# A change to a kernel

A Trainium2 kernel in raw Bass. Each change is traced through the code before it is run; then its result is given, and at the end why.

## The inputs

From the reference program:

~~~python
D_MODEL = 2048
BATCH = 1
SEQ = 256
DEPTH = 1
HEAD_DIM = 128
N_HEADS = D_MODEL // HEAD_DIM
N_HEADS_DIL = (3 * N_HEADS) // 8
N_HEADS_NSA = N_HEADS - N_HEADS_DIL
NSA_KV_GROUPS = 2
NSA_GROUP = N_HEADS_NSA // NSA_KV_GROUPS
N_NSA_BRANCHES = 3
DIL_PAIRS = ((128, 1), (512, 4), (2048, 16))
CMP_BLOCK = 32
CMP_STRIDE = 16
CMP_HIDDEN = 256
SEL_BLOCK = 64
N_SELECT = 16
NSA_WINDOW = 512
D_FF = 5632
ROPE_THETA = 10000.0
QBLK = 128
LN_EPS = 1e-5
NEG = -1e30
FORCE_BONUS = 1e4
D_DIL = N_HEADS_DIL * HEAD_DIM
D_NSA = N_HEADS_NSA * HEAD_DIM
KV_W = NSA_KV_GROUPS * HEAD_DIM
IN_COLS = 3 * D_DIL + D_NSA + 6 * KV_W + N_HEADS_NSA * N_NSA_BRANCHES
kernel_name = "hybrid_dilated_nsa_macaron_deepnorm"
_drawn_inputs = setup_inputs
def setup_inputs(seed: int = 0) -> dict:
    key = jax.random.key(seed)
    ks = jax.random.split(key, 24)
    beta = (8.0 * DEPTH) ** -0.25
    nrm = jax.random.normal
    f32 = jnp.float32
    return {
        "x": nrm(ks[0], (BATCH, SEQ, D_MODEL), f32),
        "positions": jnp.broadcast_to(jnp.arange(SEQ, dtype=jnp.int32), (BATCH, SEQ)),
        "ln1_g": 1.0 + 0.02 * nrm(ks[1], (DEPTH, D_MODEL), f32),
        "ln1_b": 0.02 * nrm(ks[2], (DEPTH, D_MODEL), f32),
        "ffn1_w1": nrm(ks[3], (DEPTH, D_MODEL, D_FF), f32) * D_MODEL ** -0.5,
        "ffn1_w3": nrm(ks[4], (DEPTH, D_MODEL, D_FF), f32) * D_MODEL ** -0.5,
        "ffn1_w2": nrm(ks[5], (DEPTH, D_FF, D_MODEL), f32) * D_FF ** -0.5 * beta,
        "w_in": nrm(ks[6], (DEPTH, D_MODEL, IN_COLS), f32) * D_MODEL ** -0.5,
        "gate_b": 0.1 * nrm(ks[7], (DEPTH, N_HEADS_NSA * N_NSA_BRANCHES), f32),
        "cmp_pe": 0.1 * nrm(ks[8], (DEPTH, 2, CMP_BLOCK, HEAD_DIM), f32),
        "cmp_w1": nrm(ks[9], (DEPTH, 2, CMP_BLOCK * HEAD_DIM, CMP_HIDDEN), f32) * (CMP_BLOCK * HEAD_DIM) ** -0.5,
        "cmp_b1": 0.02 * nrm(ks[10], (DEPTH, 2, CMP_HIDDEN), f32),
        "cmp_w2": nrm(ks[11], (DEPTH, 2, CMP_HIDDEN, HEAD_DIM), f32) * CMP_HIDDEN ** -0.5,
        "cmp_b2": 0.02 * nrm(ks[12], (DEPTH, 2, HEAD_DIM), f32),
        "w_out": nrm(ks[13], (DEPTH, D_MODEL, D_MODEL), f32) * D_MODEL ** -0.5 * beta,
        "ln2_g": 1.0 + 0.02 * nrm(ks[14], (DEPTH, D_MODEL), f32),
        "ln2_b": 0.02 * nrm(ks[15], (DEPTH, D_MODEL), f32),
        "ffn2_w1": nrm(ks[16], (DEPTH, D_MODEL, D_FF), f32) * D_MODEL ** -0.5,
        "ffn2_w3": nrm(ks[17], (DEPTH, D_MODEL, D_FF), f32) * D_MODEL ** -0.5,
        "ffn2_w2": nrm(ks[18], (DEPTH, D_FF, D_MODEL), f32) * D_FF ** -0.5 * beta,
        "ln3_g": 1.0 + 0.02 * nrm(ks[19], (DEPTH, D_MODEL), f32),
        "ln3_b": 0.02 * nrm(ks[20], (DEPTH, D_MODEL), f32),
    }
def setup_inputs(seed=0):
    import zlib
    import numpy as np
    out = dict(_drawn_inputs(seed))
    spreads = {}
    factors = {'ln1_g': 2.674,
     'gate_b': 8.0,
     'cmp_pe': 5.36,
     'cmp_b1': 36.083,
     'cmp_b2': 29.485,
     'ln2_g': 2.756,
     'ln2_b': 2.716,
     'ln3_g': 8.485,
     'ln3_b': 8.364,
     'ln1_b': 4.588}
    for name, (base, spread) in spreads.items():
        noise = np.random.default_rng([zlib.crc32(name.encode()), seed]).standard_normal(out[name].shape)
        drawn = base * np.exp(spread * noise) if base else spread * noise
        out[name] = jnp.asarray(drawn.astype(out[name].dtype))
    for name, factor in factors.items():
        out[name] = (out[name] * factor).astype(out[name].dtype)
    return out
~~~

## The kernel

This version passes the check below. Parts that the changes do not touch are left out, as marked.

~~~python
from contextlib import ExitStack
import concourse.bass as bass
from concourse import mybir
F32 = mybir.dt.float32
F32R = mybir.dt.float32r
I32 = mybir.dt.int32
ALU = mybir.AluOpType
ACT = mybir.ActivationFunctionType
AX = mybir.AxisListType
P = 128
SEQ = 256
NT = SEQ // P
DM = 2048
KT = DM // P
DFF = 5632
FT = DFF // P
HD = 128
N_DIL = 6
N_NSA = 10
KV_GROUPS = 2
NSA_GROUP = N_NSA // KV_GROUPS
N_BRANCH = 3
N_GATE = N_NSA * N_BRANCH
CMP_BLOCK = 32
CMP_STRIDE = 16
CMP_HIDDEN = 256
N_CMP = (SEQ - CMP_BLOCK) // CMP_STRIDE + 1
ROWS_CMP = KV_GROUPS * N_CMP
IN_COLS = 5150
GATE_COL = IN_COLS - N_GATE
SCALE = float(HD) ** -0.5
# ... lines 32 to 34 left out
BN = 512
# ... lines 36 to 54 left out
PROJ_FROM = [3584, 4096, 4608, 2048, 2560, 3072, 0, 512, 1024, 1536]
COL_KC, COL_VC, COL_KS, COL_VS, COL_KW, COL_VW = range(0, 1536, 256)
COL_VA_TAIL, COL_QN, COL_QA, COL_KA, COL_VA = 1536, 1792, 3072, 3840, 4608
# ... lines 58 to 78 stand in the diff
    base = (nc.sbuf_base + 63) // 64 * 64
    def at(name, shape, dt, offset):
        return nc.alloc_sbuf_tensor_at(name, shape, dt, offset=base + offset)
    o = 0
    resid = at("resid", [P, NT, DM], F32, o)
    o += NT * DM * 4
    xT_hi = at("xT_hi", [P, KT, SEQ], F32R, o)
# ... lines 86 to 98 left out
    w_lo = at("w_lo", [P, SPLITS, BK, BN], F32R, o)
    o += SPLITS * BK * BN * 4
    SMALL = o
    silu = at("silu", [P, NT, UP_COLS], F32, o)
    gated = at("gated", [P, NT, UP_COLS], F32, o + 2048)
    turned_f32 = at("turned_f32", [P, 2, BN], F32, o)
    dmask = at("dmask", [P, SEQ], F32, o)
# ... lines 106 to 114 stand in the diff
    o += 512
    vecs = at("vecs", [P, P], F32, o)
    vecsT = at("vecsT", [P, P], F32, o + 512)
    o += 1024
    cos_t = at("cos_t", [P, NT, HD // 2], F32, o)
    sin_t = at("sin_t", [P, NT, HD // 2], F32, o + 512)
# ... lines 121 to 125 left out
    mv = at("mv", [P, NT, 2], F32, o)
    std = at("std", [P, NT], F32, o + 32)
    rstd = at("rstd", [P, NT], F32, o + 64)
# ... lines 129 to 135 left out
    proj = at("proj", [P, NT, PROJ_COLS], F32, o)
    o += NT * PROJ_COLS * 4
    FREE = o
# ... lines 139 to 150 left out
    flat = at("flat", [P, CMP_BLOCK, ROWS_CMP], F32, FREE)
    bc1 = at("bc1", [P, 2, BC], F32, o)
    rt = at("rt", [P, 2, 2, 2, HD // 2], F32, o)
    hid_sum = at("hid_sum", [ROWS_CMP, 2, CMP_HIDDEN], F32, o + 2048)
    gatesT = at("gatesT", [N_GATE, SEQ], F32, o + 4096)
    flat_now_hi = at("flat_now_hi", [P, CMP_K, ROWS_CMP], F32R, FREE + 24576)
    flat_now_lo = at("flat_now_lo", [P, CMP_K, ROWS_CMP], F32R, FREE + 24576 + 1024)
# ... lines 158 to 171 stand in the diff
    cpr = at("cpr", [P, NT, N_NSA, N_CMP], F32, o + 2432)
    cst = at("cst", [P, 4, NT, N_NSA], F32, o + 3648)
    o += 3968
    hidT = at("hidT", [P, 2, 2, ROWS_CMP], F32, o)
    o += 512
    kcT = at("kcT", [P, KV_GROUPS, N_CMP], F32, o)
# ... lines 178 to 186 stand in the diff
    bc2 = at("bc2", [P, 2, BC], F32, LN_BC2)
    pos_i = at("pos_i", [P, NT + 2], I32, HT)
    pos_f = at("pos_f", [P, NT + 2], F32, HT + 32)
    invf_bc = at("invf_bc", [P, HD // 2], F32, HT + 64)
    ang = at("ang", [P, 3, HD // 2], F32, HT + 1024)
    turns = at("turns", [P, 3, HD // 2], F32, HT + 2048)
    red = at("red", [P, 2, 3, HD // 2], F32, HT + 3072)
    b1rows = at("b1rows", [4, P], F32, HT + 5120)
    with ExitStack() as ctx:
        bank = [ctx.enter_context(nc.psum_tensor(f"bank{i}", [P, 512], F32)) for i in range(8)]
        def sem(name):
            return ctx.enter_context(nc.semaphore(name))
        stage_full = [sem(f"stage_full{s}") for s in range(STAGES)]
        hi_ready, lo_ready, block_used = sem("hi_ready"), sem("lo_ready"), sem("block_used")
        x_loaded = [sem(f"x_loaded{q}") for q in range(4)]
        vecs_loaded, pos_loaded = sem("vecs_loaded"), sem("pos_loaded")
        attn_loaded, wg_loaded, bc_loaded = sem("attn_loaded"), sem("wg_loaded"), sem("bc_loaded")
        cstage_full, cw2_loaded, ln3_loaded = sem("cstage_full"), sem("cw2_loaded"), sem("ln3_loaded")
        out_stored = sem("out_stored")
        ident_ready, vecs_turned, vecs_ready = sem("ident_ready"), sem("vecs_turned"), sem("vecs_ready")
        pos_step, red_ready, trig_ready = sem("pos_step"), sem("red_ready"), sem("trig_ready")
        in_turned, in_full, in_hi, in_ready = sem("in_turned"), sem("in_full"), sem("in_hi"), sem("in_ready")
        stat_step, aggr_ready, std_ready, rstd_ready, z_ready = (
            sem("stat_step"), sem("aggr_ready"), sem("std_ready"), sem("rstd_ready"), sem("z_ready"))
        resid_step, resid_ready = sem("resid_step"), sem("resid_ready")
        silu_ready, gated_ready, hid_turned, hT_hi_ready, hT_ready = (
            sem("silu_ready"), sem("gated_ready"), sem("hid_turned"), sem("hT_hi_ready"), sem("hT_ready"))
        down_added, out_added = sem("down_added"), sem("out_added")
        proj_copied_a, proj_copied_v, wg_hi_ready, wg_ready = (
            sem("proj_copied_a"), sem("proj_copied_v"), sem("wg_hi_ready"), sem("wg_ready"))
        gate_summed, gatesT_ready, gates_turned, gates_ready = (
            sem("gate_summed"), sem("gatesT_ready"), sem("gates_turned"), sem("gates_ready"))
        tok_turned, tok_copied, flat_step, flat_ready = (
            sem("tok_turned"), sem("tok_copied"), sem("flat_step"), sem("flat_ready"))
        c_hi_ready, c_lo_ready, c_used, hid_added = (
            sem("c_hi_ready"), sem("c_lo_ready"), sem("c_used"), sem("hid_added"))
        rope_step, roped = sem("rope_step"), sem("roped")
        qk_turned, qk_even, qk_odd = sem("qk_turned"), sem("qk_even"), sem("qk_odd")
        sums_turned, hidT_ready, kvc_summed, kvc_step, kvc_ready = (
            sem("sums_turned"), sem("hidT_ready"), sem("kvc_summed"), sem("kvc_step"), sem("kvc_ready"))
        kc_turned, kcT_ready, cmp_scored, cmp_step, cmp_shifted, cmp_exp, cmp_ready = (
            sem("kc_turned"), sem("kcT_ready"), sem("cmp_scored"), sem("cmp_step"), sem("cmp_shifted"),
            sem("cmp_exp"), sem("cmp_ready"))
# ... lines 230 to 245 stand in the diff
        @block.sync
        def _(sp):
            def slot_free(q, s):
# ... lines 249 to 290 left out
            for q in range(4):
                for t in range(NT):
                    sp.wait_ge(final_ready[t], q + 1)
                    sp.dma_start(out[0, t * P:(t + 1) * P, q * BN:(q + 1) * BN],
                                 resid[:, t, q * BN:(q + 1) * BN]).then_inc(out_stored, 16)
            sp.wait_ge(out_stored, 16 * 4 * NT)
        @block.tensor
        def _(pe):
# ... lines 299 to 302 left out
            def split_block(accs, src, q, s, kt, n, first, last):
                pe.wait_ge(lo_ready, 4 * q + s + 1)
                for k in range(n):
                    for t in range(NT):
                        col = slice(t * P, (t + 1) * P)
                        mm = product(accs[t][:, :], (src[0][:, kt + k, col], src[1][:, kt + k, col]),
# ... lines 309 to 313 left out
            T = bank[4]
            def turn_quarter(n0, q, src_ready):
                src_ready(q)
                for j in (2 * q, 2 * q + 1):
# ... lines 318 to 320 left out
                    for k in range(2):
                        for t in range(NT):
                            mm = pe.transpose(bank[5 + n % 2][:, k * SEQ + t * P:k * SEQ + (t + 1) * P],
                                              resid[:, t, (2 * j + k) * P:(2 * j + k + 1) * P], ident[:, :])
                    mm.then_inc(in_turned, 1)
            def turn_hidden(m):
                pe.wait_ge(gated_ready, m + 1)
                pe.wait_ge(hT_ready, m + 1)
                for f in range(UP_F):
                    for t in range(NT):
                        mm = pe.transpose(T[:, f * SEQ + t * P:f * SEQ + (t + 1) * P],
# ... lines 332 to 351 left out
            def down(q0, m0, d0):
                with pe.Fori(0, DOWN_CHUNKS // 2) as i:
# ... lines 354 to 361 left out
                    pe.wait_ge(down_added, d0 + 2 * i + 2)
# ... lines 363 to 367 left out
            pe.transpose(bank[7][:, P:P + 4], b1rows[:, :], ident[0:4, 0:4]).then_inc(vecs_turned, 1)
# ... lines 369 to 373 left out
            def compress(cb):
                pe.wait_ge(c_lo_ready, cb + 1)
                pe.wait_ge(hid_added, cb + 1)
                for k in range(CMP_K):
                    mm = product(bank[7][0:ROWS_CMP, 0:CMP_HIDDEN], (flat_now_hi[:, k, :], flat_now_lo[:, k, :]),
                                 (c_hi[:, k, :], c_lo[:, k, :]), k == 0, k == CMP_K - 1)
                mm.then_inc(c_used, 1)
            first_chunk(Q_PROJ, KT // 2, lambda q: pe.wait_ge(z_ready, q + 1))
# ... lines 382 to 384 left out
            for a in range(4):
                for t in range(NT):
                    mm = pe.transpose(bank[5 + a // 2][:, (a % 2) * SEQ + t * P:(a % 2) * SEQ + (t + 1) * P],
                                      proj[:, t, a * HD:(a + 1) * HD], ident[:, :])
            mm.then_inc(tok_turned, 1)
            split_block(B, xT, Q_PROJ + 1, 1, BK, BK, False, False)
            pe.wait_ge(wg_ready, 1)
            for k in range(KT):
                mm = product(T[0:N_GATE, 0:SEQ], (wg_hi[:, k, :], wg_lo[:, k, :]),
                             (xT_hi[:, k, :], xT_lo[:, k, :]), k == 0, k == KT - 1)
            mm.then_inc(gate_summed, 1)
# ... lines 396 to 398 left out
            for t in range(NT):
                mm = pe.transpose(T[:, SEQ + t * 32:SEQ + t * 32 + N_GATE], gatesT[:, t * P:(t + 1) * P],
                                  ident[0:N_GATE, 0:N_GATE])
            mm.then_inc(gates_turned, 1)
# ... lines 403 to 410 left out
            for a in range(4):
                mm = pe.transpose(bank[5][:, a * 32:a * 32 + ROWS_CMP],
# ... lines 413 to 471 stand in the diff
                if step == STEP_CMP_OUT:
                    pe.wait_ge(hidT_ready, 4)
                    pe.wait_ge(cw2_loaded, 32)
# ... lines 475 to 497 stand in the diff
                if step >= LAG_PV:
                    values(step - LAG_PV)
            pe.wait_ge(mix_ready, N_DIL + N_NSA)
            with pe.Fori(0, OUT_CHUNKS // 2) as i:
                for j, accs in enumerate((A, B)):
                    if j == 1:
                        pe.wait_ge(out_added, 2 * i + 1)
                    for s in range(STAGES):
                        split_block(accs, xT, Q_OUT + 2 * i + j, s, s * BK, BK, s == 0, s == STAGES - 1)
                pe.wait_ge(out_added, 2 * i + 2)
            first_chunk(Q_UP2, KT, lambda q: pe.wait_ge(z_ready, 4 + q + 1))
# ... lines 509 to 511 left out
        def _(act):
            def hi(q, s):
# ... lines 514 to 516 left out
                act.activation(w_hi[:, s % SPLITS, :, :], stage[:, s, :, :], ACT.Copy).then_inc(hi_ready, 1)
            def full_quarter(n0, q, vec):
                for j in (2 * q, 2 * q + 1):
# ... lines 520 to 527 left out
                    for k in range(2):
                        kt = 2 * j + k
                        a = act.activation(turned_f32[:, n % 2, k * SEQ:(k + 1) * SEQ],
                                           bank[5 + n % 2][:, k * SEQ:(k + 1) * SEQ], ACT.Identity,
                                           scale=vecsT[:, vec + kt:vec + kt + 1],
                                           bias=vecsT[:, vec + KT + kt:vec + KT + kt + 1])
# ... lines 534 to 577 left out
            for a, start in enumerate((0, CMP_BLOCK - CMP_STRIDE)):
                tok = positions[0, start:start + N_CMP * CMP_STRIDE].rearrange("(n c) -> n c", c=CMP_STRIDE)
                col = (0, CMP_STRIDE - 1)[a]
# ... lines 581 to 600 left out
            def compress_hi(i, j):
# ... lines 602 to 605 left out
                act.activation(c_hi[:, :, :], cstage[:, :, :], ACT.Copy).then_inc(c_hi_ready, 1)
# ... lines 607 to 644 left out
            for j in range(2):
                for half in range(2):
# ... lines 647 to 690 stand in the diff
                    hi(Q_OUT + n + b // STAGES, b % STAGES)
            std_of(1)
# ... lines 693 to 698 left out
            for q in range(4):
                piece = resid[:, 1, q * BN:(q + 1) * BN]
                act.activation(piece, piece, ACT.Identity, scale=rstd[:, 1:2], bias=nmr[:, 1:2]
                               ).then_inc(z_ready, 1)
        @block.vector
        def _(dve):
            A, B = bank[0:2], bank[2:4]
            def lo(q, s):
                dve.wait_ge(hi_ready, 4 * q + s + 1)
                dve.tensor_tensor(w_lo[:, s % SPLITS, :, :], stage[:, s, :, :], w_hi[:, s % SPLITS, :, :],
                                  ALU.subtract).then_inc(lo_ready, 1)
            def split_quarter(n0, q):
                for j in (2 * q, 2 * q + 1):
# ... lines 712 to 716 left out
                    dve.tensor_tensor(xT_lo[:, 2 * j:2 * j + 2, :], src, xT_hi[:, 2 * j:2 * j + 2, :],
                                      ALU.subtract).then_inc(in_ready, 1)
            def hidden_lo(m, f):
                dve.wait_ge(hT_hi_ready, m + 1)
                part = (slice(None), bass.ds(f, UP_F), slice(None))
                dve.tensor_tensor(hT_lo[part], bank[4][:, :].rearrange("p (f n) -> p f n", f=UP_F),
                                  hT_hi[part], ALU.subtract).then_inc(hT_ready, 1)
            def first_blocks(q, n0, vec=0, between=()):
# ... lines 725 to 730 stand in the diff
                split_quarter(n0, 2)
                lo(q, 2)
# ... lines 733 to 759 left out
            def add(accs, q_end, n, factor, added):
# ... lines 761 to 766 left out
            def stats(n, added, a0):
                cols = bass.ds(n * BN, BN)
                dve.wait_ge(added, a0 + n + 2)
                for t in range(NT):
                    a = dve.bn_stats(bn[:, t, bass.ds(n, 1), :].rearrange("p a s -> p (a s)"), resid[:, t, cols])
                a.then_inc(stat_step, 1)
            def down_step(q0, n, accs, a0, last=False):
                per = DOWN_BLOCKS // STAGES
# ... lines 775 to 783 stand in the diff
                    a = dve.bn_aggr(mv[:, t, :], bn[:, t, :, :].rearrange("p c s -> p (c s)"))
                a.then_inc(aggr_ready, 1)
                dve.wait_ge(std_ready, l + 1)
# ... lines 787 to 798 stand in the diff
                steps[0] += 1
                dve.wait_ge(pos_step, steps[0])
            for counter in (hT_ready, down_added, out_added):
# ... lines 802 to 833 left out
            def proj_step(p, accs, between=None, cmp=None):
# ... lines 835 to 839 left out
                dve.tensor_copy(proj[:, 1, bass.ds(p * BN, BN)], accs[1][:, :]).then_inc(proj_copied_v, 1)
                if cmp is not None:
# ... lines 842 to 844 left out
                    dve.tensor_tensor(hid_sum[:, j, :], bank[7][0:ROWS_CMP, 0:CMP_HIDDEN], hid_sum[:, j, :],
                                      ALU.add).then_inc(hid_added, 1)
# ... lines 847 to 869 left out
            dve.tensor_copy(gates[:, :, :], bank[4][:, SEQ:SEQ + 64].rearrange("p (t n) -> p t n", n=32)[
                :, :, 0:N_GATE]).then_inc(gates_ready, 1)
# ... lines 872 to 904 stand in the diff
                                  ).then_inc(mix_ready, 1)
            def chain(sem_, count):
# ... lines 907 to 910 left out
                return go
            def compressed_kv():
# ... lines 913 to 919 stand in the diff
                sin = cos_c[0:N_CMP, 1, :].unsqueeze(1).unsqueeze(1).broadcast_to([N_CMP, KV_GROUPS, 2, HD // 2])
                dve.tensor_tensor(crt[:, 0], k, cos, ALU.mult)
                go(dve.tensor_tensor(crt[:, 1], k, sin, ALU.mult))
                dve.tensor_tensor(k[:, :, 0, :], crt[:, 0, :, 0, :], crt[:, 1, :, 1, :], ALU.subtract)
                dve.tensor_tensor(k[:, :, 1, :], crt[:, 0, :, 1, :], crt[:, 1, :, 0, :], ALU.add
# ... lines 925 to 934 stand in the diff
                go(dve.tensor_reduce(cst[:, 0], csc[:, :, :, :], AX.X, ALU.max))
                dve.tensor_tensor(csc[:, :, :, :], csc[:, :, :, :],
                                  cst[:, 0].unsqueeze(3).broadcast_to([P, NT, N_NSA, N_CMP]), ALU.subtract
                                  ).then_inc(cmp_shifted, 1)
            def compressed_softmax_b():
                go = chain(cmp_step, [2])
                dve.wait_ge(cmp_exp, 1)
                for t in range(NT):
                    a = dve.tensor_tensor(cex[:, t], cex[:, t],
                                          cmpm[:, 1, t, :].unsqueeze(1).broadcast_to([P, N_NSA, N_CMP]), ALU.mult)
                go(a)
                go(dve.tensor_reduce(cst[:, 1], cex[:, :, :, :], AX.X, ALU.add))
                go(dve.tensor_scalar(cst[:, 2], cst[:, 1], 1e-30, None, ALU.max))
                go(dve.reciprocal(cst[:, 1], cst[:, 2]))
                go(dve.tensor_tensor(cst[:, 3], cst[:, 1],
                                     gates[:, :, :].rearrange("p t (h b) -> p t h b", b=N_BRANCH)[:, :, :, 0],
                                     ALU.mult))
                dve.tensor_tensor(cpr[:, :, :, :], cex[:, :, :, :],
# ... lines 953 to 979 stand in the diff
                    q = Q_OUT + 2 * i + j
                    lo(q, 2)
# ... lines 982 to 989 stand in the diff
            lo(Q_DOWN2, 1)
            for n in range(DOWN_CHUNKS):
                down_step(Q_DOWN2, n, (A, B)[n % 2], DOWN_CHUNKS, n == DOWN_CHUNKS - 1)
            norm(2, 12)
            dve.reciprocal(rstd[:, :], std[:, :]).then_inc(inv_ready, 1)
            dve.wait_ge(inv_ready, NU + 1)
            dve.scalar_tensor_tensor(out=nmr[:, :], in0=mv[:, :, 0], scalar=-1.0, in1=rstd[:, :],
                                     op0=ALU.mult, op1=ALU.mult).then_inc(rstd_ready, 1)
            dve.wait_ge(ln3_loaded, 32)
            for q in range(4):
                cols = slice(q * BN, (q + 1) * BN)
                piece = resid[:, 0, cols]
                dve.scalar_tensor_tensor(out=piece, in0=piece, scalar=mv[:, 0, 0:1], in1=ln3_g_bc[:, cols],
                                         op0=ALU.subtract, op1=ALU.mult).then_inc(final_step, 1)
                dve.wait_ge(z_ready, 8 + q + 1)
# ... lines 1005 to 1007 left out
                dve.scalar_tensor_tensor(out=piece, in0=piece, scalar=rstd[:, 0:1], in1=ln3_b_bc[:, cols],
                                         op0=ALU.mult, op1=ALU.add).then_inc(final_ready[0], 1)
        @block.gpsimd
        def _(pool):
            pool.memset(eps_t[:, :], EPS)
            pool.memset(ident[:, :], 0.0).then_inc(ident_ready, 1)
# ... lines 1014 to 1020 left out
            def scale_resid(g, b, bc, turned, n_before):
                pool.wait_ge(in_turned, turned)
                for q in range(DM // BC):
# ... lines 1024 to 1030 left out
                    pool.tensor_scalar(bc[:, :, :], bc[:, :, :], ALPHA, None, ALU.mult).then_inc(resid_step, 1)
# ... lines 1032 to 1049 left out
            pool.tensor_tensor(wg_lo[:, :, :], wg[:, :, :], wg_hi[:, :, :], ALU.subtract).then_inc(wg_ready, 1)
# ... lines 1051 to 1074 left out
            for p, col, heads in ROPE_RUNS:
                pool.wait_ge(proj_copied_a, p + 1)
                pool.wait_ge(proj_copied_v, p + 1)
                for t in range(NT):
                    cos = cos_t[:, t, :].unsqueeze(1).unsqueeze(1).broadcast_to([P, 2, 2, HD // 2])
                    sin = sin_t[:, t, :].unsqueeze(1).unsqueeze(1).broadcast_to([P, 2, 2, HD // 2])
                    for h in range(0, heads, 2):
# ... lines 1082 to 1085 left out
                        pool.tensor_tensor(rt[:, 1], v, sin, ALU.mult).then_inc(rope_step, 1)
                        pool.wait_ge(rope_step, 2 * n + 1)
                        pool.tensor_tensor(v[:, :, 0, :], rt[:, 0, :, 0, :], rt[:, 1, :, 1, :], ALU.subtract)
                        pool.tensor_tensor(v[:, :, 1, :], rt[:, 0, :, 1, :], rt[:, 1, :, 0, :], ALU.add
                                           ).then_inc(rope_step, 1)
                        n += 1
                pool.wait_ge(rope_step, 2 * n)
                pool.sem_inc(roped, 1)
            pool.wait_ge(c_used, CMP_BLOCKS + 1)
# ... lines 1095 to 1108 stand in the diff
            pool.dma_start(ln3_g_bc[:, :], ln3_g[0:1, :].broadcast_to([P, DM])).then_inc(ln3_loaded, 16)
            pool.dma_start(ln3_b_bc[:, :], ln3_b[0:1, :].broadcast_to([P, DM])).then_inc(ln3_loaded, 16)
            pool.wait_ge(ln3_loaded, 32)
            for q in range(4):
                piece = resid[:, 1, q * BN:(q + 1) * BN]
# ... lines 1114 to 1118 left out
def _constants():
# ... lines 1120 to 1125 left out
    dil = np.where((d >= 0) & (count > 0), np.log(np.maximum(count, 1)) / SCALE, -1e30).astype(f)
# ... lines 1127 to 1145 left out
~~~

## The check

Each version is built for the chip and then run in the instruction-level simulator with its race detector on. The run must end, and the outputs must be finite and agree with the reference within bounds. A version can fail by a data race, a semaphore race, a deadlock, NaN or inf, wrong values, a read of memory that it has not written, or a refusal by the build. The simulator fills memory that was never written with NaN and refuses most reads of bytes that still belong to an earlier tile.

## Change 1, to the kernel above

~~~diff
--- before.py
+++ after.py
@@ -58,21 +58,28 @@
 PROJ_COLS = PROJ_CHUNKS * BN
 ROPE_RUNS = [(1, COL_KS, 2), (2, COL_KW, 2), (3, COL_QN, 2), (4, 2048, 4), (5, 2560, 4),
              (6, 3072, 4), (7, 3584, 4), (8, 4096, 4)]
-TURNED = [COL_KS, COL_KS + HD, COL_KW, COL_KW + HD] + list(range(COL_QN, COL_VA, HD))
-T_KS, T_KW, T_QN, T_QA, T_KA = 0, 2, 4, 14, 20
+_DIL = [(COL_QA + h * HD, COL_KA + h * HD) for h in range(N_DIL)]
+_NSA_Q = [(COL_QN + h * HD, COL_QN + (h + 1) * HD) for h in range(0, N_NSA, 2)]
+_NSA_K = [(COL_KS, COL_KS + HD), (COL_KW, COL_KW + HD)]
+PAIRS = [_DIL[0], _DIL[1], _DIL[2], _NSA_Q[0], _DIL[3], _NSA_Q[1], _DIL[4], _NSA_Q[2], _DIL[5], _NSA_Q[3],
+         _NSA_Q[4], _NSA_K[0], _NSA_K[1]]
+PAIRS_FIRST = (0, 2)
+PAIRS_AT = {0: (2, 4), 1: (4, 6), 2: (6, 8), 3: (8, 11), 4: (11, 13)}
+T_OF = {col: i for i, col in enumerate(c for pair in PAIRS for c in pair)}
 CMP_K = 8
 CMP_BLOCKS = 2 * CMP_BLOCK // CMP_K
 TWO_PI_1, TWO_PI_2 = 6.28125, 0.0019350051879882812
 TWO_PI_3 = 6.283185307179586 - TWO_PI_1 - TWO_PI_2
 PI = 3.1415925
 MAGIC = 12582912.0
-UNITS = [(h, t, "dil") for h in range(N_DIL) for t in range(NT)]
-UNITS += [(N_DIL + h, t, b) for h in range(N_NSA) for t in range(NT) for b in ("slc", "win")]
+UNITS = [(h, "dil") for h in range(N_DIL)]
+UNITS += [(N_DIL + h, b) for h in range(N_NSA) for b in ("slc", "win")]
 NU = len(UNITS)
 HEAD_LAST = {h: max(u for u in range(NU) if UNITS[u][0] == h) for h in range(N_DIL + N_NSA)}
-LAG_TURN, LAG_PV = 4, 5
-E_RING, MASKED_RING = 6, 3
-STEP_CMP_OUT, STEP_CMP_TURN, STEP_CMP_SCORE = 1, 5, 7
+TRI = 3 * P
+LAG_TURN, LAG_PV, LAG_MIX = 2, 3, 4
+E_RING = 4
+STEP_CMP_OUT, STEP_CMP_TURN, STEP_CMP_SCORE = 1, 3, (4, 5)
 def layer(nc, x, positions, ln1_g, ln1_b, ffn1_w1, ffn1_w3, ffn1_w2, w_in, gate_b, cmp_pe, cmp_w1,
           cmp_b1, cmp_w2, cmp_b2, w_out, ln2_g, ln2_b, ffn2_w1, ffn2_w3, ffn2_w2, ln3_g, ln3_b,
           inv_freq, dil_mask, causal_mask, cmp_mask, out):
@@ -106,9 +113,9 @@
     cmask = at("cmask", [P, SEQ], F32, o + 1024)
     cmpm = at("cmpm", [P, 2, NT, N_CMP], F32, o + 2048)
     gates = at("gates", [P, NT, N_GATE], F32, o + 2304)
-    negmax = at("negmax", [P, NU], F32, o + 2912)
-    rowsum = at("rowsum", [P, NU], F32, o + 3136)
-    rinv = at("rinv", [P, NU], F32, o + 3360)
+    negmax = at("negmax", [P, NU, NT], F32, o + 2912)
+    rowsum = at("rowsum", [P, NU, NT], F32, o + 3136)
+    rinv = at("rinv", [P, NU, NT], F32, o + 3360)
     gate_bT = at("gate_bT", [N_GATE, 1], F32, o + 3584)
     o += 4096
     ident = at("ident", [P, P], F32, o)
@@ -158,14 +165,12 @@
     o += 5120
     assert o <= HT + 2 * FT * SEQ * 4
     o = FREE
-    qkT = at("qkT", [P, len(TURNED), SEQ], F32, o)
-    o += len(TURNED) * SEQ * 4
-    masked = at("masked", [P, MASKED_RING, SEQ], F32, o)
-    o += MASKED_RING * SEQ * 4
-    probs = at("probs", [P, E_RING, SEQ], F32, o)
-    o += E_RING * SEQ * 4
-    probsT = at("probsT", [P, 2, NT, P], F32, o)
-    o += 2048
+    qkT = at("qkT", [P, len(T_OF), SEQ], F32, o)
+    o += len(T_OF) * SEQ * 4
+    probs = at("probs", [P, E_RING, TRI], F32, o)
+    o += E_RING * TRI * 4
+    probsT = at("probsT", [P, 2, TRI], F32, o)
+    o += 2 * TRI * 4
     csc = at("csc", [P, NT, N_NSA, N_CMP], F32, o)
     cex = at("cex", [P, NT, N_NSA, N_CMP], F32, o + 1216)
     crt = at("crt", [N_CMP, 2, KV_GROUPS, 2, HD // 2], F32, o)
@@ -178,9 +183,8 @@
     o += 128
     cw2 = at("cw2", [P, 4, HD], F32, o)
     o += 2048
-    cprT = at("cprT", [N_CMP, 2, P], F32, o)
-    o += 1024
-    assert o <= FREE + 44032 + 2048
+    cprT = at("cprT", [N_CMP, 2, SEQ], F32, o)
+    o += 2048
     kvc = at("kvc", [N_CMP, 4, HD], F32, o)
     b2_bc = at("b2_bc", [N_CMP, 2, HD], F32, FREE + 48128)
     assert o + 2048 <= FREE + 48128
@@ -230,16 +234,17 @@
         scored, masked_ready, exp_ready, inv_ready, probs_ready = (
             sem("scored"), sem("masked_ready"), sem("exp_ready"), sem("inv_ready"),
             sem("probs_ready"))
-        probs_turned, probsT_ready, valued = (
-            sem("probs_turned"), [sem("probsT_ready0"), sem("probsT_ready1")], sem("valued"))
+        probs_turned, probsT_even, probsT_odd, valued = (
+            sem("probs_turned"), sem("probsT_even"), sem("probsT_odd"), sem("valued"))
         mix_hi_ready, mix_ready = sem("mix_hi_ready"), sem("mix_ready")
         final_step, final_g = sem("final_step"), sem("final_g")
         final_ready = [sem("final_ready0"), sem("final_ready1")]
         def flat_rows(i, j):
             return bass.ds(CMP_K * i + j * CMP_BLOCK, CMP_K)
         def taken(u):
-            t = UNITS[u][1]
-            return probsT_ready[t], sum(UNITS[v][1] == t for v in range(u + 1))
+            return (probsT_odd if u % 2 else probsT_even), u // 2 + 1
+        def pair_copied(n):
+            return (qk_odd if n % 2 else qk_even), n // 2 + 1
         block = ctx.enter_context(nc.Block())
         def rows(w, kt, n):
             return w[kt * P:(kt + n) * P, :].rearrange("(k p) n -> p k n", p=P)
@@ -413,59 +418,68 @@
                                   hid_sum[:, a // 2, (a % 2) * P:(a % 2 + 1) * P],
                                   ident[0:ROWS_CMP, 0:ROWS_CMP])
             mm.then_inc(sums_turned, 1)
-            for n in range(len(TURNED) // 2):
-                if n >= 2:
-                    pe.wait_ge(qk_odd if n % 2 else qk_even, n // 2)
-                for a in range(2):
-                    for t in range(NT):
-                        col = TURNED[2 * n + a]
-                        mm = pe.transpose(bank[6 + n % 2][:, a * SEQ + t * P:a * SEQ + (t + 1) * P],
-                                          proj[:, t, col:col + HD], ident[:, :])
-                mm.then_inc(qk_turned, 1)
-            pe.wait_ge(qk_even, 7)
-            pe.wait_ge(qk_odd, 6)
+            def turn_pairs(first, end):
+                for n in range(first, end):
+                    if n >= 2:
+                        pe.wait_ge(*pair_copied(n - 2))
+                    for a in range(2):
+                        for t in range(NT):
+                            col = PAIRS[n][a]
+                            mm = pe.transpose(bank[6 + n % 2][:, a * SEQ + t * P:a * SEQ + (t + 1) * P],
+                                              proj[:, t, col:col + HD], ident[:, :])
+                    mm.then_inc(qk_turned, 1)
+            turn_pairs(*PAIRS_FIRST)
             pe.wait_ge(gates_ready, 1)
             pe.wait_ge(proj_copied_a, PROJ_CHUNKS)
             pe.wait_ge(proj_copied_v, PROJ_CHUNKS)
-            def q_slot(h):
-                return T_QA + h if h < N_DIL else T_QN + h - N_DIL
             def scores(u):
-                h, t, br = UNITS[u]
-                k = {"dil": T_KA + h, "slc": T_KS + (h - N_DIL) // NSA_GROUP,
-                     "win": T_KW + (h - N_DIL) // NSA_GROUP}[br]
+                h, br = UNITS[u]
+                g = (h - N_DIL) // NSA_GROUP
+                q = T_OF[COL_QA + h * HD if br == "dil" else COL_QN + (h - N_DIL) * HD]
+                k = T_OF[{"dil": COL_KA + h * HD, "slc": COL_KS + g * HD, "win": COL_KW + g * HD}[br]]
+                pe.wait_ge(*pair_copied(q // 2))
+                pe.wait_ge(*pair_copied(k // 2))
                 if u >= 2:
-                    pe.wait_ge(masked_ready, u - 1)
-                n = (t + 1) * P
-                pe.matmul(bank[u % 2][:, 0:n], qkT[:, q_slot(h), t * P:(t + 1) * P], qkT[:, k, 0:n],
-                          start=True, stop=True).then_inc(scored, 1)
+                    pe.wait_ge(masked_ready, NT * (u - 1))
+                for t in range(NT):
+                    pe.matmul(bank[u % 2][:, t * P:(2 * t + 1) * P], qkT[:, q, t * P:(t + 1) * P],
+                              qkT[:, k, 0:(t + 1) * P], start=True, stop=True).then_inc(scored, 1)
             def turn_probs(u):
-                h, t, br = UNITS[u]
+                h, br = UNITS[u]
                 pe.wait_ge(probs_ready, u + 1)
                 if u >= 2:
                     pe.wait_ge(*taken(u - 2))
-                for k in range(t + 1):
-                    mm = pe.transpose(bank[2 + u % 2][:, k * P:(k + 1) * P],
-                                      probs[:, u % E_RING, k * P:(k + 1) * P], ident[:, :])
                 if br == "slc":
-                    pe.wait_ge(cmp_ready, 1)
-                    mm = pe.transpose(bank[2 + u % 2][0:N_CMP, 2 * P:3 * P], cpr[:, t, h - N_DIL, :],
-                                      ident[:, :])
+                    if h == N_DIL:
+                        pe.wait_ge(cmp_ready, 1)
+                        pe.wait_ge(*pair_copied(len(PAIRS) - 1))
+                        pe.wait_ge(*pair_copied(len(PAIRS) - 2))
+                    if h >= N_DIL + 2:
+                        pe.wait_ge(*taken(u - 4))
+                    for t in range(NT):
+                        pe.transpose(bank[6 + h % 2][0:N_CMP, t * P:(t + 1) * P], cpr[:, t, h - N_DIL, :],
+                                     ident[:, :])
+                for a in range(3):
+                    mm = pe.transpose(bank[2 + u % 2][:, a * P:(a + 1) * P],
+                                      probs[:, u % E_RING, a * P:(a + 1) * P], ident[:, :])
                 mm.then_inc(probs_turned, 1)
             def values(u):
-                h, t, br = UNITS[u]
-                if t == 0 and br != "win" and h >= 2:
+                h, br = UNITS[u]
+                if br != "win" and h >= 2:
                     pe.wait_ge(mix_ready, h - 1)
+                if br == "dil" and h == 1:
+                    pe.wait_ge(kcT_ready, 1)
                 pe.wait_ge(*taken(u))
                 g = (h - N_DIL) // NSA_GROUP
-                o = bank[4 + h % 2][:, t * P:(t + 1) * P]
+                o = bank[4 + h % 2]
                 col = {"dil": COL_VA + h * HD if h < 4 else COL_VA_TAIL + (h - 4) * HD,
                        "slc": COL_VS + g * HD, "win": COL_VW + g * HD}[br]
                 if br == "slc":
-                    pe.matmul(o, kvc[:, 2 + g, :], cprT[:, t, :], start=True, stop=False)
-                for k in range(t + 1):
-                    mm = pe.matmul(o, proj[:, k, col:col + HD], probsT[:, u % 2, k, :],
-                                   start=(br == "dil" and k == 0), stop=(br != "slc" and k == t))
-                mm.then_inc(valued, 1)
+                    pe.matmul(o[:, 0:SEQ], kvc[:, 2 + g, :], cprT[:, h % 2, :], start=True, stop=False)
+                pe.matmul(o[:, 0:SEQ], proj[:, 0, col:col + HD], probsT[:, u % 2, 0:SEQ],
+                          start=(br == "dil"), stop=(br != "slc"))
+                pe.matmul(o[:, P:SEQ], proj[:, 1, col:col + HD], probsT[:, u % 2, SEQ:TRI],
+                          start=False, stop=(br != "slc")).then_inc(valued, 1)
             for step in range(NU + LAG_PV):
                 if step < NU:
                     scores(step)
@@ -475,23 +489,27 @@
                     for a in range(4):
                         j, g = a // 2, a % 2
                         for half in range(2):
-                            mm = pe.matmul(bank[6][0:N_CMP, a * HD:(a + 1) * HD],
+                            mm = pe.matmul(bank[5][0:N_CMP, a * HD:(a + 1) * HD],
                                            hidT[:, j, half, g * N_CMP:(g + 1) * N_CMP],
                                            cw2[:, 2 * j + half, :], start=(half == 0), stop=(half == 1))
                     mm.then_inc(kvc_summed, 1)
                 if step == STEP_CMP_TURN:
                     pe.wait_ge(kvc_ready, 1)
                     for g in range(KV_GROUPS):
-                        mm = pe.transpose(bank[7][:, g * N_CMP:(g + 1) * N_CMP], kvc[:, g, :],
+                        mm = pe.transpose(bank[5][:, g * N_CMP:(g + 1) * N_CMP], kvc[:, g, :],
                                           ident[0:N_CMP, 0:N_CMP])
                     mm.then_inc(kc_turned, 1)
-                if step == STEP_CMP_SCORE:
+                if step in PAIRS_AT:
+                    turn_pairs(*PAIRS_AT[step])
+                if step in STEP_CMP_SCORE:
+                    t = STEP_CMP_SCORE.index(step)
                     pe.wait_ge(kcT_ready, 1)
-                    for t in range(NT):
-                        for h in range(N_NSA):
-                            c = (t * N_NSA + h) * N_CMP
-                            mm = pe.matmul(bank[6][:, c:c + N_CMP], qkT[:, T_QN + h, t * P:(t + 1) * P],
-                                           kcT[:, h // NSA_GROUP, :], start=True, stop=True)
+                    pe.wait_ge(*pair_copied(11))
+                    pe.wait_ge(*pair_copied(10))
+                    for h in range(N_NSA):
+                        c = (t * N_NSA + h) * N_CMP
+                        mm = pe.matmul(bank[7][:, c:c + N_CMP], qkT[:, T_OF[COL_QN + h * HD], t * P:(t + 1) * P],
+                                       kcT[:, h // NSA_GROUP, :], start=True, stop=True)
                     mm.then_inc(cmp_scored, 1)
                 if step >= LAG_TURN and step - LAG_TURN < NU:
                     turn_probs(step - LAG_TURN)
@@ -647,44 +665,43 @@
                     a = 2 * j + half
                     act.activation(hidT[:, j, half, :], bank[5][:, a * 32:a * 32 + ROWS_CMP], ACT.Gelu_apprx_tanh,
                                    bias=b1T[:, 2 * j + half:2 * j + half + 1]).then_inc(hidT_ready, 1)
-            for n in range(1, len(TURNED) // 2, 2):
-                act.wait_ge(qk_turned, n + 1)
-                act.activation(qkT[:, 2 * n:2 * n + 2, :], bank[7][:, :].rearrange("p (a n) -> p a n", a=2),
-                               ACT.Copy).then_inc(qk_odd, 1)
+            def copy_pairs(first, end):
+                for n in range(first, end):
+                    if n % 2:
+                        act.wait_ge(qk_turned, n + 1)
+                        act.activation(qkT[:, 2 * n:2 * n + 2, :],
+                                       bank[7][:, :].rearrange("p (a n) -> p a n", a=2), ACT.Copy
+                                       ).then_inc(qk_odd, 1)
             def exps(u):
-                h, t, br = UNITS[u]
-                n = (t + 1) * P
-                act.wait_ge(masked_ready, u + 1)
-                if u >= E_RING:
-                    act.wait_ge(probs_turned, u - E_RING + 1)
-                act.activation(probs[:, u % E_RING, 0:n], masked[:, u % MASKED_RING, 0:n], ACT.Exp,
-                               bias=negmax[:, u:u + 1], scale=-1.0, accum_out=rowsum[:, u:u + 1]
-                               ).then_inc(exp_ready, 1)
+                for t in range(NT):
+                    act.wait_ge(masked_ready, NT * u + t + 1)
+                    e = probs[:, u % E_RING, t * P:(2 * t + 1) * P]
+                    act.activation(e, e, ACT.Exp, bias=negmax[:, u, t:t + 1], scale=-1.0,
+                                   accum_out=rowsum[:, u, t:t + 1]).then_inc(exp_ready, 1)
             def take_turned(u):
-                h, t, br = UNITS[u]
                 act.wait_ge(probs_turned, u + 1)
                 if u >= 2:
                     act.wait_ge(valued, u - 1)
-                if br == "slc":
-                    act.activation(cprT[:, t, :], bank[2 + u % 2][0:N_CMP, 2 * P:3 * P], ACT.Copy)
-                act.activation(probsT[:, u % 2, 0:t + 1, :],
-                               bank[2 + u % 2][:, 0:(t + 1) * P].rearrange("p (k n) -> p k n", n=P), ACT.Copy
-                               ).then_inc(probsT_ready[t], 1)
+                act.activation(probsT[:, u % 2, :], bank[2 + u % 2][:, 0:TRI], ACT.Copy
+                               ).then_inc(probsT_odd, 1)
             def mix_hi(h):
                 act.wait_ge(valued, HEAD_LAST[h] + 1)
                 act.activation(xT_hi[:, h, :], bank[4 + h % 2][:, 0:SEQ], ACT.Copy).then_inc(mix_hi_ready, 1)
-            for step in range(NU + LAG_PV):
+            copy_pairs(*PAIRS_FIRST)
+            for step in range(NU + LAG_MIX):
                 if step < NU:
                     exps(step)
-                if step == STEP_CMP_SCORE + 2:
+                if step in PAIRS_AT:
+                    copy_pairs(*PAIRS_AT[step])
+                if step == STEP_CMP_SCORE[1] + 2:
                     act.wait_ge(cmp_shifted, 1)
                     act.activation(cex[:, :, :, :], csc[:, :, :, :], ACT.Exp, scale=SCALE).then_inc(cmp_exp, 1)
-                if step >= LAG_TURN and step - LAG_TURN < NU and UNITS[step - LAG_TURN][1] == 1:
+                if LAG_TURN <= step < NU + LAG_TURN and (step - LAG_TURN) % 2:
                     take_turned(step - LAG_TURN)
                 if step == NU + 1:
                     hi(Q_OUT, 1)
                 for h in HEAD_LAST:
-                    if HEAD_LAST[h] == step - LAG_PV:
+                    if HEAD_LAST[h] == step - LAG_MIX:
                         mix_hi(h)
             with act.Fori(0, OUT_CHUNKS) as n:
                 for b in range(2, STAGES + 2):
@@ -725,6 +742,9 @@
                 split_quarter(n0, 0)
                 if vec is None:
                     lo(q, 0)
+                else:
+                    normalise(2)
+                    normalise(3)
                 split_quarter(n0, 1)
                 if vec is None:
                     lo(q, 1)
@@ -775,9 +795,14 @@
                 for b in range(2, DOWN_BLOCKS + (not last)):
                     lo(q0 + per * n + b // STAGES, b % STAGES)
                 add(accs, q0 + per * (n + 1), n, 0.5, down_added)
+                stats(n, down_added, a0)
                 if not last:
                     lo(q0 + per * (n + 1), 1)
-                stats(n, down_added, a0)
+            def normalise(q):
+                for t in range(NT):
+                    piece = resid[:, t, q * BN:(q + 1) * BN]
+                    a = dve.tensor_scalar(piece, piece, mv[:, t, 0:1], rstd[:, t:t + 1], ALU.subtract, ALU.mult)
+                a.then_inc(z_ready, 1)
             def norm(l, s_end):
                 dve.wait_ge(stat_step, s_end)
                 for t in range(NT):
@@ -787,12 +812,8 @@
                 if l < 2:
                     dve.reciprocal(rstd[:, :], std[:, :]).then_inc(rstd_ready, 1)
                     dve.wait_ge(rstd_ready, l + 1)
-                    for q in range(4):
-                        for t in range(NT):
-                            piece = resid[:, t, q * BN:(q + 1) * BN]
-                            a = dve.tensor_scalar(piece, piece, mv[:, t, 0:1], rstd[:, t:t + 1],
-                                                  ALU.subtract, ALU.mult)
-                        a.then_inc(z_ready, 1)
+                    normalise(0)
+                    normalise(1)
             steps = [0]
             def step(ins):
                 ins.then_inc(pos_step, 1)
@@ -872,33 +893,35 @@
             with dve.Fori(0, (PROJ_CHUNKS - 2) // 2) as i:
                 proj_step(2 * i + 2, A, None, (i, 0))
                 proj_step(2 * i + 3, B, None, (i, 1))
-            for n in range(0, len(TURNED) // 2, 2):
-                dve.wait_ge(qk_turned, n + 1)
-                dve.tensor_copy(qkT[:, 2 * n:2 * n + 2, :], bank[6][:, :].rearrange("p (a n) -> p a n", a=2)
-                                ).then_inc(qk_even, 1)
+            def copy_pairs(first, end):
+                for n in range(first, end):
+                    if n % 2 == 0:
+                        dve.wait_ge(qk_turned, n + 1)
+                        dve.tensor_copy(qkT[:, 2 * n:2 * n + 2, :],
+                                        bank[6][:, :].rearrange("p (a n) -> p a n", a=2)).then_inc(qk_even, 1)
             def mask_scores(u):
-                h, t, br = UNITS[u]
-                n = (t + 1) * P
+                h, br = UNITS[u]
                 m = dmask if br == "dil" else cmask
-                dve.wait_ge(scored, u + 1)
-                if u >= MASKED_RING:
-                    dve.wait_ge(exp_ready, u - MASKED_RING + 1)
-                dve.tensor_tensor_reduce(masked[:, u % MASKED_RING, 0:n], bank[u % 2][:, 0:n], m[:, SEQ - n:SEQ],
-                                         -SCALE, 3e38, ALU.add, ALU.min, negmax[:, u:u + 1]
-                                         ).then_inc(masked_ready, 1)
+                if u >= E_RING:
+                    dve.wait_ge(probs_turned, u - E_RING + 1)
+                for t in range(NT):
+                    n = (t + 1) * P
+                    dve.wait_ge(scored, NT * u + t + 1)
+                    dve.tensor_tensor_reduce(probs[:, u % E_RING, t * P:(2 * t + 1) * P],
+                                             bank[u % 2][:, t * P:(2 * t + 1) * P], m[:, SEQ - n:SEQ],
+                                             -SCALE, 3e38, ALU.add, ALU.min, negmax[:, u, t:t + 1]
+                                             ).then_inc(masked_ready, 1)
             def invert(u):
-                dve.wait_ge(exp_ready, u + 1)
-                dve.reciprocal(rinv[:, u:u + 1], rowsum[:, u:u + 1]).then_inc(inv_ready, 1)
+                dve.wait_ge(exp_ready, NT * (u + 1))
+                dve.reciprocal(rinv[:, u, :], rowsum[:, u, :]).then_inc(inv_ready, 1)
             def take_turned(u):
-                h, t, br = UNITS[u]
+                h, br = UNITS[u]
                 dve.wait_ge(probs_turned, u + 1)
                 if u >= 2:
                     dve.wait_ge(valued, u - 1)
                 if br == "slc":
-                    dve.tensor_copy(cprT[:, t, :], bank[2 + u % 2][0:N_CMP, 2 * P:3 * P])
-                dve.tensor_copy(probsT[:, u % 2, 0:t + 1, :],
-                                bank[2 + u % 2][:, 0:(t + 1) * P].rearrange("p (k n) -> p k n", n=P)
-                                ).then_inc(probsT_ready[t], 1)
+                    dve.tensor_copy(cprT[:, h % 2, :], bank[6 + h % 2][0:N_CMP, 0:SEQ])
+                dve.tensor_copy(probsT[:, u % 2, :], bank[2 + u % 2][:, 0:TRI]).then_inc(probsT_even, 1)
             def mix_lo(h):
                 dve.wait_ge(mix_hi_ready, h + 1)
                 dve.tensor_tensor(xT_lo[:, h, :], bank[4 + h % 2][:, 0:SEQ], xT_hi[:, h, :], ALU.subtract
@@ -913,7 +936,7 @@
                 go = chain(kvc_step, [0])
                 dve.wait_ge(kvc_summed, 1)
                 go(dve.tensor_tensor(kvc[:, :, :].rearrange("p (j g) d -> p j g d", j=2),
-                                     bank[6][0:N_CMP, :].rearrange("p (j g d) -> p j g d", j=2, g=2),
+                                     bank[5][0:N_CMP, :].rearrange("p (j g d) -> p j g d", j=2, g=2),
                                      b2_bc[:, :, :].unsqueeze(2).broadcast_to([N_CMP, 2, KV_GROUPS, HD]), ALU.add))
                 k = kvc[:, 0:KV_GROUPS, :].rearrange("p g (x d) -> p g x d", x=2)
                 cos = cos_c[0:N_CMP, 0, :].unsqueeze(1).unsqueeze(1).broadcast_to([N_CMP, KV_GROUPS, 2, HD // 2])
@@ -925,10 +948,10 @@
                                   ).then_inc(kvc_ready, 1)
             def compressed_softmax_a():
                 go = chain(cmp_step, [0])
-                dve.wait_ge(cmp_scored, 1)
+                dve.wait_ge(cmp_scored, NT)
                 for t in range(NT):
                     a = dve.tensor_tensor(
-                        csc[:, t], bank[6][:, t * N_NSA * N_CMP:(t + 1) * N_NSA * N_CMP].rearrange(
+                        csc[:, t], bank[7][:, t * N_NSA * N_CMP:(t + 1) * N_NSA * N_CMP].rearrange(
                             "p (h n) -> p h n", n=N_CMP),
                         cmpm[:, 0, t, :].unsqueeze(1).broadcast_to([P, N_NSA, N_CMP]), ALU.add)
                 go(a)
@@ -953,27 +976,30 @@
                                   cst[:, 3].unsqueeze(3).broadcast_to([P, NT, N_NSA, N_CMP]), ALU.mult
                                   ).then_inc(cmp_ready, 1)
             dve.wait_ge(attn_loaded, 16 * 4)
-            for s in range(NU + LAG_PV):
+            copy_pairs(*PAIRS_FIRST)
+            for s in range(NU + LAG_MIX):
                 if s < NU:
                     mask_scores(s)
-                if s == STEP_CMP_OUT + 2:
+                if s in PAIRS_AT:
+                    copy_pairs(*PAIRS_AT[s])
+                if s == STEP_CMP_OUT + 1:
                     compressed_kv()
-                if s == STEP_CMP_TURN + 1:
+                if s == STEP_CMP_TURN:
                     dve.wait_ge(kc_turned, 1)
-                    dve.tensor_copy(kcT[:, :, :], bank[7][:, 0:ROWS_CMP].rearrange("p (g n) -> p g n", g=KV_GROUPS)
+                    dve.tensor_copy(kcT[:, :, :], bank[5][:, 0:ROWS_CMP].rearrange("p (g n) -> p g n", g=KV_GROUPS)
                                     ).then_inc(kcT_ready, 1)
-                if s == STEP_CMP_SCORE + 1:
+                if s == STEP_CMP_SCORE[1] + 1:
                     compressed_softmax_a()
-                if s == STEP_CMP_SCORE + 3:
-                    compressed_softmax_b()
                 if 1 <= s <= NU:
                     invert(s - 1)
-                if s >= LAG_TURN and s - LAG_TURN < NU and UNITS[s - LAG_TURN][1] == 0:
+                if s == STEP_CMP_SCORE[1] + 2:
+                    compressed_softmax_b()
+                if LAG_TURN <= s < NU + LAG_TURN and (s - LAG_TURN) % 2 == 0:
                     take_turned(s - LAG_TURN)
                 if s == NU + 1:
                     lo(Q_OUT, 1)
                 for h in HEAD_LAST:
-                    if HEAD_LAST[h] == s - LAG_PV:
+                    if HEAD_LAST[h] == s - LAG_MIX:
                         mix_lo(h)
             with dve.Fori(0, OUT_CHUNKS // 2) as i:
                 for j, accs in enumerate((A, B)):
@@ -982,8 +1008,8 @@
                     lo(q, 3)
                     lo(q + 1, 0)
                     add(accs, q + 1, 2 * i + j, 1.0, out_added)
+                    stats(2 * i + j, out_added, 0)
                     lo(q + 1, 1)
-                    stats(2 * i + j, out_added, 0)
             norm(1, 8)
             first_blocks(Q_UP2, KT)
             up(Q_UP2, UP_CHUNKS, 3)
@@ -1095,14 +1121,15 @@
             pool.dma_start(cw2[:, :, :], cmp_w2[0].rearrange("j (h p) d -> p (j h) d", p=P)).then_inc(cw2_loaded, 16)
             pool.dma_start(b2_bc[:, :, :], cmp_b2[0:1].broadcast_to([N_CMP, 2, HD])).then_inc(cw2_loaded, 16)
             pool.wait_ge(gates_ready, 1)
-            for u, (h, t, br) in enumerate(UNITS):
-                e = probs[:, u % E_RING, 0:(t + 1) * P]
+            for u, (h, br) in enumerate(UNITS):
                 pool.wait_ge(inv_ready, u + 1)
-                if br == "dil":
-                    w = pool.tensor_scalar(e, e, rinv[:, u:u + 1], None, ALU.mult)
-                else:
-                    c = (h - N_DIL) * N_BRANCH + (1 if br == "slc" else 2)
-                    w = pool.tensor_scalar(e, e, rinv[:, u:u + 1], gates[:, t, c:c + 1], ALU.mult, ALU.mult)
+                for t in range(NT):
+                    e = probs[:, u % E_RING, t * P:(2 * t + 1) * P]
+                    if br == "dil":
+                        w = pool.tensor_scalar(e, e, rinv[:, u, t:t + 1], None, ALU.mult)
+                    else:
+                        c = (h - N_DIL) * N_BRANCH + (1 if br == "slc" else 2)
+                        w = pool.tensor_scalar(e, e, rinv[:, u, t:t + 1], gates[:, t, c:c + 1], ALU.mult, ALU.mult)
                 w.then_inc(probs_ready, 1)
             scale_resid(ln2_g, ln2_b, bc2, 3 * KT // 2, DM // BC)
             pool.wait_ge(block_used, 4 * Q_DOWN2)
~~~

### Trace

1. The hunks in order.
- Constants: `PAIRS` (13 pairs, 26 slots), `PAIRS_AT`, `T_OF`; `UNITS` drops t, so NU = 6 + 20 = 26; `TRI` = 384; lags 2, 3, 4; `E_RING` = 4.
- `negmax`, `rowsum`, `rinv` become [P, NU, NT].
- `masked` goes; `probs`, `probsT`, `cprT` are reshaped; one assert goes.
- Semaphores `probsT_even`/`probsT_odd`; `taken`, `pair_copied`.
- PE: `turn_pairs` interleaved with the steps, waits `qk_even >= 7` and `qk_odd >= 6` removed; `scores` issues two matmuls into `bank[u % 2]`; `cpr` transposes move to banks 6/7; `values` writes 256 columns.
- PE: `kvc` sum and turn move to bank 5, compressed scores to bank 7 at steps 4 and 5.
- ScalarE: `copy_pairs` (odd), in-place `exps`, odd `take_turned`, `LAG_MIX`.
- VectorE: `normalise(2)` and `normalise(3)` move into `first_blocks`; `stats` moves ahead of `lo`.
- VectorE: `copy_pairs` (even), `mask_scores` per t, reads of banks 5 and 7, new step order.
- GpSimd: scaling per t.

2. Space. `negmax` needs 26 × 2 × 4 = 208 bytes against a spacing of 224. From FREE: 26624 + 6144 + 3072 = 35840; plus 3968, 512, 128, 2048, 2048 gives 44544; `kvc` ends at 46592 ≤ 48128. `cw2` lies at 40448 to 42496. What else is placed there (lines 139 to 150) is left out.

3. Scores, PE side. For u = 0, t = 0 writes `bank[0][:, 0:128]` and raises `scored` to 1; t = 1 writes `bank[0][:, 128:384]` and raises it to 2. Each matmul carries `.then_inc(scored, 1)`, and no wait stands between the two. All waits of `scores` come before the `for t` loop. Both outputs cover partitions 0 to 127.

4. Scores, VectorE side. `mask_scores(0)` at t = 0 runs `dve.wait_ge(scored, NT * u + t + 1)`, which is `scored >= 1`, and then `tensor_tensor_reduce` reads `bank[0][:, 0:128]`. Is that read ordered against the t = 1 matmul into the same bank? The value 1 is reached when the t = 0 matmul completes, so the read may start while the second matmul writes columns 128 to 384. In the other direction, PE waits on `masked_ready` only as `NT * (u - 1)` for u ≥ 2, which covers unit u − 2 and not the t = 0 read of unit u. The other wait of `mask_scores`, `probs_turned >= u - 3`, concerns unit u − 4 and is absent for u < 4. Neither access is therefore ordered with the other.

5. Do disjoint columns make this safe? The Trainium skill, page "PSUM — Partial Sum Buffer", states that two engines on one bank × quadrant at once raise `PSUM_COLLISION`, whether they touch the same bytes or disjoint columns, and that PSUM must be guarded by bank × quadrant and not by address. Here a TensorE write and a VectorE read share bank 0 on all four quadrants. Before the change each unit had one matmul per bank, fully awaited by `scored >= u + 1`. The pattern repeats in every unit: u = 13 in bank 1 waits for 27 while the second matmul gives 28; u = 25 waits for 51 against 52. This is a bank conflict from step 0 onward.

6. Reuse of the score banks across units. `scores(2)` waits `masked_ready >= 2`, both reads of unit 0; `scores(25)` waits 48, both reads of unit 23. ScalarE no longer touches these banks in `exps`, since it works in place on `probs`. Closed.

7. Pair turning. Pair n goes to `bank[6 + n % 2]` after `pair_copied(n - 2)`: n = 2 waits `qk_even >= 1`, n = 3 waits `qk_odd >= 1`, n = 12 waits `qk_even >= 6` (pair 10). Availability: unit 0 needs pair 0, unit 1 pair 1, unit 2 pair 2 (turned at step 0), unit 3 pair 4 (step 1), unit 4 pair 6 (step 2), unit 5 pair 8 (step 3); unit 6 needs pairs 3 and 11 (step 4). Every pair is turned before its `scores`. At step 3 PE waits for the copy of pair 8 before turning pair 10; VectorE copies pair 8 after `mask_scores(3)`, which needs only `scores(3)`, already issued. No cycle there.

8. Bank 5. At step 1 PE writes it after `hidT_ready >= 4`, which ends ScalarE's reads of the hidden sums. The four groups use `start=(half == 0)` one after another, each complete before the next clears the bits, so the sums are right. `compressed_kv` reads after `kvc_summed`; the turn at step 3 waits `kvc_ready`; `values(1)` at step 4 writes bank 5 after `kcT_ready >= 1`, which the copy out of bank 5 raises.

9. Bank 7, compressed scores. Step 4 turns pairs 11 and 12, then waits `pair_copied(11)`, `qk_odd >= 6`, before writing bank 7; that also covers pairs 3 to 9, and `pair_copied(10)` covers the last query pair. VectorE reads after `cmp_scored >= 2`. The `cpr` transposes for h = 6 wait `cmp_ready` and the copies of pairs 12 and 11; h = 7 writes bank 7 later in PE order, after `cmp_ready`, which follows that read through the chain.

10. Compressed softmax timing. VectorE step 6 raises `cmp_shifted`; ScalarE step 7 runs `exps(7)` first, needing `masked_ready >= 16` from `mask_scores(7)`, which precedes `compressed_softmax_b` in VectorE step 7. `cmp_ready` is needed by `turn_probs(6)` at PE step 8. `mask_scores(7)` needs `probs_turned >= 4`, from step 5. The waits can all be met.

11. `probs` ring and turned copies. Slot u % 4 is rewritten after `probs_turned >= u - 3`; `exps` follows `masked_ready`, GpSimd follows `inv_ready`, which follows `exp_ready >= 2(u + 1)`. The slc units are u = 6, 8, …, all even, so VectorE copies `cprT`; `taken(u - 4)` frees `bank[6 + h % 2]` for h ≥ 8. `valued >= u - 1` frees `probsT` and `cprT`.

12. `values` layout. `probsT` holds [keys 0, queries 0], [keys 0, queries 1], [keys 1, queries 1]. The first matmul takes columns 0:256 with `proj[:, 0]`, the second adds 256:384 into `o[:, 128:256]` with `proj[:, 1]`, which matches causality. The second matmul has `start=False` after a first one with `stop=True` for dil and win; the skill says the last-matmul flag has no effect on the written bits, so on the chip it accumulates. How the builder treats it cannot be told from the printed lines. `mix_hi` waits `valued >= HEAD_LAST + 1`; reuse waits `mix_ready >= h - 1`.

13. `normalise(2)`, `normalise(3)` run after `split_quarter(n0, 0)`, which depends on PE's quarter 0 and `z_ready >= 1`, already raised. The `z_ready` order and total of four per norm are kept. The call of `first_blocks` for `Q_PROJ` is left out. `stats` waits `added >= a0 + n + 2`, raised by the `add` just before it on the same engine.

14. Weighing. Counts, layouts and the other bank hand-overs close on printed waits, and no deadlock appears. The fault found is that of steps 4 and 5: the t = 0 read of `bank[u % 2]` has no order with the t = 1 matmul into the same bank, in every unit, first at u = 0. The bytes are disjoint, so values alone would not expose it, and a pass remains possible if only bytes are compared. The forecast is a data race by PSUM bank conflict on bank 0.

Verdict before the run: it fails with a data race (chance of passing: 22 in 100).

### Result

The version failed with a data race.

~~~text
PsumBankConflict: PSUM bank conflict (core 0): DVE READ(bank0) and the earlier PE WRITE(bank0) both use PSUM bank 0, partitions 0-31, and nothing orders them: the earlier instruction is PE instruction #4546 and engine DVE is only synchronized with PE instructions through #4545.
Prior Instruction I-2543 :  PE Matmult out=[dt.float32@bank0_set+128:[[512, 128], [1, 256]]] in=[dt.float32@qkT_101_set+256:[[6656, 128], [1, 256]], dt.float32@qkT_101_set+128:[[6656, 128], [1, 128]]] start_tensor_calc=True stop_tensor_calc=True tile_size=(128, 128) tile_position=(0, 0)  update:S[scored]++1
Current Instruction I-6084 : DVE TENSOR_TENSOR_REDUCE_ADD_MIN wait:S[scored]>=1 out=[dt.float32@probs_102_set:[[1536, 128], [1, 128]], dt.float32@negmax_66_set:[[52, 128], [1, 1]]] in=[dt.float32@bank0_set:[[512, 128], [1, 128]], dt.float32@dmask_62_set+128:[[256, 128], [1, 128]], 300000000000000000000000000000000000000, -0.08838834764831845] isa_opcode=174 verify=True op_name=TENSOR_TENSOR_REDUCE_ADD_MIN rd1_en=True subdim=0 shape=CustomDveShape.TTSS imm2=0.0 row=1 perf_max=0 stateful=False 
~~~

## Why change 1 failed

Another version passed the same check. Against the failing version:

~~~diff
--- before.py
+++ after.py
@@ -442,8 +442,9 @@
                 if u >= 2:
                     pe.wait_ge(masked_ready, NT * (u - 1))
                 for t in range(NT):
-                    pe.matmul(bank[u % 2][:, t * P:(2 * t + 1) * P], qkT[:, q, t * P:(t + 1) * P],
-                              qkT[:, k, 0:(t + 1) * P], start=True, stop=True).then_inc(scored, 1)
+                    mm = pe.matmul(bank[u % 2][:, t * P:(2 * t + 1) * P], qkT[:, q, t * P:(t + 1) * P],
+                                   qkT[:, k, 0:(t + 1) * P], start=True, stop=True)
+                mm.then_inc(scored, 1)
             def turn_probs(u):
                 h, br = UNITS[u]
                 pe.wait_ge(probs_ready, u + 1)
@@ -477,7 +478,7 @@
                 if br == "slc":
                     pe.matmul(o[:, 0:SEQ], kvc[:, 2 + g, :], cprT[:, h % 2, :], start=True, stop=False)
                 pe.matmul(o[:, 0:SEQ], proj[:, 0, col:col + HD], probsT[:, u % 2, 0:SEQ],
-                          start=(br == "dil"), stop=(br != "slc"))
+                          start=(br == "dil"), stop=False)
                 pe.matmul(o[:, P:SEQ], proj[:, 1, col:col + HD], probsT[:, u % 2, SEQ:TRI],
                           start=False, stop=(br != "slc")).then_inc(valued, 1)
             for step in range(NU + LAG_PV):
@@ -904,9 +905,9 @@
                 m = dmask if br == "dil" else cmask
                 if u >= E_RING:
                     dve.wait_ge(probs_turned, u - E_RING + 1)
+                dve.wait_ge(scored, u + 1)
                 for t in range(NT):
                     n = (t + 1) * P
-                    dve.wait_ge(scored, NT * u + t + 1)
                     dve.tensor_tensor_reduce(probs[:, u % E_RING, t * P:(2 * t + 1) * P],
                                              bank[u % 2][:, t * P:(2 * t + 1) * P], m[:, SEQ - n:SEQ],
                                              -SCALE, 3e38, ALU.add, ALU.min, negmax[:, u, t:t + 1]
~~~

In `scores`, both matmuls of a unit write `bank[u % 2]`, and each carries `.then_inc(scored, 1)`. In `mask_scores`, `dve.wait_ge(scored, NT * u + t + 1)` is `scored >= 1` at u = 0, t = 0, met once the first matmul (columns 0:128) completes. I-6084 then reads those columns while I-2543, the t = 1 matmul into columns 128:384 of bank 0, is unordered with it: the message has VectorE synchronized through PE #4545, one short of #4546.

The rule is in the Trainium skill, page "PSUM — Partial Sum Buffer": two engines on one bank × quadrant collide even at disjoint columns, so the guard goes by bank. The message agrees. In the kernel before the change, a unit had one matmul, covered by `scored >= u + 1`.

The repair is a cure. `mm.then_inc(scored, 1)` sits on the last matmul only, and `dve.wait_ge(scored, u + 1)` precedes both reads. That page states that matmuls complete in program order, so the one increment covers both writes.

A chip would be harmed whenever the two accesses overlap: the page reports `PSUM_COLLISION`, status 1004 and mostly wrong data for a colliding read (not run for this kernel).

The trace in hindsight. Steps 4 and 5 decided it; the message names that pair in bank 0.

Step 6, "ScalarE no longer touches these banks": false of the earlier code, where `exps` read `masked` in SBUF, not banks 0 and 1.

Step 14, "values alone would not expose it": false for a chip, where the PSUM page reports wrong data for colliding reads. Its doubt that only bytes are compared is settled: the check goes by bank.

Step 12's doubt about the builder is settled, since the build passed; how the simulator takes `start=False` after `stop=True` is not settled by this message. Step 13 rested on left-out lines, the bodies of `add` and `split_quarter`. No second fault was named.

To carry over. When a change packs several matmul outputs into one PSUM bank and signals each separately, check that the reader's first wait value covers every matmul into that bank × quadrant that does not itself wait for the read, not only the one whose columns it reads.
